# A change to a kernel

A Trainium2 kernel in Tile. Each change is traced through the code before it is run; then its result is given, and at the end why.

## The inputs

From the reference program:

~~~python
D_MODEL = 2048
BATCH = 1
SEQ = 256
DEPTH = 1
MIX_WIDTH = D_MODEL
POOL_WIDTH = MIX_WIDTH // 2
POOL_WINDOWS = (2, 4, 8, 16)
POOL_GROUP = POOL_WIDTH // len(POOL_WINDOWS)
ATTN_WIDTH = MIX_WIDTH - POOL_WIDTH
HEAD_DIM = 128
N_HEADS = ATTN_WIDTH // HEAD_DIM
DILATED_PATTERNS = ((128, 1), (512, 4), (2048, 16))
MAX_WINDOW = max(w for w, _ in DILATED_PATTERNS)
Q_BLOCK = 128
IN_WIDTH = POOL_WIDTH + 3 * ATTN_WIDTH
D_FF = 4 * D_MODEL
NORM_EPS = 1e-6
kernel_name = "hybrid_pool_dilated_attn_block"
_drawn_inputs = setup_inputs
def setup_inputs(seed: int = 0) -> dict:
    key = jax.random.key(seed)
    ks = jax.random.split(key, 12)
    f32 = jnp.float32
    x = jax.random.normal(ks[0], (BATCH, SEQ, D_MODEL), f32)
    norm_mix_g = 1.0 + 0.05 * jax.random.normal(ks[1], (DEPTH, D_MODEL), f32)
    w_in = jax.random.normal(ks[2], (DEPTH, D_MODEL, IN_WIDTH), f32) * D_MODEL ** -0.5
    pool_w = jax.random.normal(ks[3], (DEPTH, len(POOL_WINDOWS), POOL_GROUP, POOL_GROUP), f32) * POOL_GROUP ** -0.5
    pool_scale = 1.0 + 0.1 * jax.random.normal(ks[4], (DEPTH, POOL_WIDTH), f32)
    pool_out_norm_g = 1.0 + 0.05 * jax.random.normal(ks[5], (DEPTH, POOL_WIDTH), f32)
    attn_out_norm_g = 1.0 + 0.05 * jax.random.normal(ks[6], (DEPTH, ATTN_WIDTH), f32)
    w_out = jax.random.normal(ks[7], (DEPTH, MIX_WIDTH, D_MODEL), f32) * MIX_WIDTH ** -0.5
    norm_mlp_g = 1.0 + 0.05 * jax.random.normal(ks[8], (DEPTH, D_MODEL), f32)
    w_up = jax.random.normal(ks[9], (DEPTH, D_MODEL, D_FF), f32) * D_MODEL ** -0.5
    w_down = jax.random.normal(ks[10], (DEPTH, D_FF, D_MODEL), f32) * D_FF ** -0.5
    norm_final_g = 1.0 + 0.05 * jax.random.normal(ks[11], (D_MODEL,), f32)
    return {"x": x, "norm_mix_g": norm_mix_g, "w_in": w_in, "pool_w": pool_w,
            "pool_scale": pool_scale, "pool_out_norm_g": pool_out_norm_g,
            "attn_out_norm_g": attn_out_norm_g, "w_out": w_out, "norm_mlp_g": norm_mlp_g,
            "w_up": w_up, "w_down": w_down, "norm_final_g": norm_final_g}
def setup_inputs(seed=0):
    import zlib
    import numpy as np
    out = dict(_drawn_inputs(seed))
    spreads = {}
    factors = {}
    for name, (base, spread) in spreads.items():
        noise = np.random.default_rng([zlib.crc32(name.encode()), seed]).standard_normal(out[name].shape)
        drawn = base * np.exp(spread * noise) if base else spread * noise
        out[name] = __import__('jax').numpy.asarray(drawn.astype(out[name].dtype))
    for name, factor in factors.items():
        out[name] = (out[name] * factor).astype(out[name].dtype)
    return out
~~~

## The kernel

This version passes the check below.

~~~python
from contextlib import ExitStack
import concourse.bass as bass
import concourse.tile as tile
from concourse import mybir
from concourse._compat import with_exitstack
F32 = mybir.dt.float32
F32R = mybir.dt.float32r
AF = mybir.ActivationFunctionType
OP = mybir.AluOpType
AX = mybir.AxisListType
P = 128
S = 256
TT = S // P
D = 2048
KT = D // P
POOL = 1024
HD = 128
GROUPS = 4
GW = POOL // GROUPS
DFF = 8192
CA = 512
CB = 256
EPS = 1e-6
SCALE = HD ** -0.5
AHEAD = 4
RAW_AHEAD = 3
@with_exitstack
def hybrid_block(ctx: ExitStack, tc: tile.TileContext, xT, x, w_v, w_qkp, w_out, w_up, w_down,
                 pool_w, pool_scale, g_mix, g_cat, g_mlp, g_final, ident_in, negdist_in, lncount_in, out):
    nc = tc.nc
    ctx.enter_context(tc.manual_schedule())
    const = ctx.enter_context(tc.tile_pool(name="const", bufs=1))
    big = ctx.enter_context(tc.tile_pool(name="big", bufs=1))
    wraw = ctx.enter_context(tc.tile_pool(name="wraw", bufs=RAW_AHEAD + 1))
    wsplit = ctx.enter_context(tc.tile_pool(name="wsplit", bufs=AHEAD + 1))
    work = ctx.enter_context(tc.tile_pool(name="work", bufs=2))
    small = ctx.enter_context(tc.tile_pool(name="small", bufs=2))
    ps_acc = ctx.enter_context(tc.tile_pool(name="ps_acc", bufs=2, space=bass.MemoryType.PSUM))
    ps_tp = ctx.enter_context(tc.tile_pool(name="ps_tp", bufs=2, space=bass.MemoryType.PSUM))
    ps_at = ctx.enter_context(tc.tile_pool(name="ps_at", bufs=1, space=bass.MemoryType.PSUM))
    st = {}
    warm = const.tile([P, 1], F32, name="warm")
    nc.vector.memset(warm, 1.0)
    nc.scalar.activation(warm, warm, AF.Sqrt)
    gmix = const.tile([P, KT], F32, name="gmix")
    nc.scalar.dma_start(gmix, g_mix)
    h_op = big.tile([P, KT, 2, S], F32R, name="h_op", tag="setA")
    x_in = big.tile([P, 2, KT * S], F32, name="x_in", tag="setB")
    xt = x_in[:, 0].rearrange("p (k s) -> p k s", k=KT)
    xrows = x_in[:, 1].rearrange("p (t d) -> p t d", t=TT)
    def put(op, kt, src, gain):
        nc.scalar.activation(op[:, kt, 0], src, AF.Copy, scale=gain)
        nc.vector.scalar_tensor_tensor(op[:, kt, 1], src, gain, op[:, kt, 0].bitcast(F32),
                                       op0=OP.mult, op1=OP.subtract)
    def rsqrt_mean(ssq, n, name):
        m = small.tile([P, TT], F32, name=name + "_m", tag="rs_m")
        nc.vector.tensor_scalar(m, ssq, 1.0 / n, EPS, op0=OP.mult, op1=OP.add)
        s = small.tile([P, TT], F32, name=name + "_s", tag="rs_s")
        nc.scalar.activation(s, m, AF.Sqrt)
        r0 = small.tile([P, TT], F32, name=name + "_r0", tag="rs_r0")
        nc.vector.reciprocal(r0, s)
        t = small.tile([P, TT], F32, name=name + "_t", tag="rs_t")
        nc.vector.tensor_tensor(t, r0, r0, op=OP.mult)
        nc.vector.tensor_tensor(t, t, m, op=OP.mult)
        nc.vector.tensor_scalar(t, t, -0.5, 1.5, op0=OP.mult, op1=OP.add)
        r = const.tile([P, TT], F32, name=name)
        nc.vector.tensor_tensor(r, r0, t, op=OP.mult)
        return r
    order = []
    raws, splits, accs, tasks = {}, {}, {}, {}
    def load(t, pieces=1):
        if t >= len(order):
            return
        raws[t] = wraw.tile([P, 2048], F32, name="raw")
        n = 2048 // pieces
        for i in range(pieces):
            nc.sync.dma_start(raws[t][:, i * n:(i + 1) * n], order[t]["w"][:, i * n:(i + 1) * n])
    def split(s, pieces=1):
        t, half = divmod(s, 2)
        if t >= len(order):
            return
        src = raws[t][:, half * 1024:(half + 1) * 1024]
        hi = wsplit.tile([P, 1024], F32R, name="w_hi")
        lo = wsplit.tile([P, 1024], F32R, name="w_lo")
        splits[s] = (hi, lo)
        n = 1024 // pieces
        for i in range(pieces):
            c = slice(i * n, (i + 1) * n)
            nc.scalar.activation(hi[:, c], src[:, c], AF.Copy)
            nc.vector.tensor_tensor(lo[:, c], src[:, c], hi[:, c].bitcast(F32), op=OP.subtract)
    def products(s):
        t, half = divmod(s, 2)
        o = order[t]
        if half == 0 and o["first"]:
            accs[o["key"]] = ps_acc.tile([P, 2, 512], F32, name="acc")
        acc = accs[o["key"]]
        op = o["operand"]()
        hi, lo = splits.pop(s)
        kts = o["kts"]
        kts = kts[half * len(kts) // 2:(half + 1) * len(kts) // 2]
        for i, kt in enumerate(kts):
            first = o["first"] and half == 0 and i == 0
            last = o["last"] and half == 1 and i == len(kts) - 1
            if o["form"] == "A":
                c = slice(i * CA, (i + 1) * CA)
                for tt in range(TT):
                    q = slice(tt * P, (tt + 1) * P)
                    nc.tensor.matmul(acc[:, tt], op[:, kt, 0, q], hi[:, c], start=first, stop=False)
                    nc.tensor.matmul(acc[:, tt], op[:, kt, 0, q], lo[:, c], start=False, stop=False)
                    nc.tensor.matmul(acc[:, tt], op[:, kt, 1, q], hi[:, c], start=False, stop=last)
            else:
                for b in range(2):
                    c = slice(i * CB + b * P, i * CB + (b + 1) * P)
                    nc.tensor.matmul(acc[:, b], hi[:, c], op[:, kt].rearrange("p a s -> p (a s)"),
                                     start=first, stop=False)
                    nc.tensor.matmul(acc[:, b, S:], lo[:, c], op[:, kt, 0], start=False, stop=last)
    def add_a(w, key, kqs, operand, end):
        for n, kq in enumerate(kqs):
            order.append(dict(form="A", w=w(kq), kts=[kq * 4 + i for i in range(4)], key=key, first=n == 0,
                              last=n == len(kqs) - 1, operand=operand, end=end if n == len(kqs) - 1 else None))
    def add_b(w, key, operand, end):
        for n in range(2):
            order.append(dict(form="B", w=w(n), kts=[n * 8 + i for i in range(8)], key=key, first=n == 0,
                              last=n == 1, operand=operand, end=end if n == 1 else None))
    def at(step, f, *a):
        tasks.setdefault(step, []).append((f, a))
    def joined(key):
        acc = accs.pop(key)
        cross = work.tile([P, 2, S], F32, name="cross", tag="cross")
        nc.scalar.activation(cross, acc[:, :, S:], AF.Copy)
        z = work.tile([P, 2, S], F32, name="z", tag="z")
        nc.vector.tensor_tensor(z, acc[:, :, :S], cross, op=OP.add)
        return z
    def stat_x(tt):
        if tt == 0:
            st["ssx"] = const.tile([P, TT], F32, name="ssx")
        t = xrows[:, tt]
        nc.scalar.activation(t, t, AF.Square, accum_out=st["ssx"][:, tt:tt + 1])
    def norm_x():
        st["rx"] = rsqrt_mean(st["ssx"], D, "rx")
    def spread_rx():
        p = ps_tp.tile([P, S], F32, name="tp")
        for tt in range(TT):
            nc.tensor.transpose(p[:, tt * P:(tt + 1) * P], st["rx"][:, tt:tt + 1].to_broadcast([P, P]), ident)
        st["rrow"] = const.tile([P, S], F32, name="rrow")
        nc.vector.tensor_copy(st["rrow"], p)
    def scaled(key):
        z = joined(key)
        nc.vector.tensor_tensor(z, z, st["rrow"][:, None, :].to_broadcast([P, 2, S]), op=OP.mult)
        return z
    def evac_qk(step, key):
        z = scaled(key)
        t = work.tile([P, 2, 2, S], F32R, name=key[0] + "T", tag=key[0] + "T", bufs=2 if key[0] == "q" else 1)
        st[key] = t
        nc.scalar.activation(t[:, :, 0], z, AF.Copy)
        nc.vector.tensor_tensor(t[:, :, 1], z, t[:, :, 0].bitcast(F32), op=OP.subtract)
        if key[0] == "k":
            for i in range(2):
                h = key[1] * 2 + i
                b = step + 2 + 3 * i
                at(b, scores, h)
                at(b + 3, turn_p, h)
                at(b + 5, weigh, h)
            if key[1] == 3:
                at(step + 11, square_sums, "attn")
    def evac_v(step, key):
        acc = accs.pop(key)
        t = big.tile([P, TT, 2, CA], F32R, name="v_parts", tag="v%d" % key[1])
        st[key] = t
        for tt in range(TT):
            r = st["rx"][:, tt:tt + 1]
            nc.scalar.activation(t[:, tt, 0], acc[:, tt], AF.Copy, scale=r)
            nc.vector.scalar_tensor_tensor(t[:, tt, 1], acc[:, tt], r, t[:, tt, 0].bitcast(F32),
                                           op0=OP.mult, op1=OP.subtract)
    def scores(h):
        q, k = st["q", h // 2][:, h % 2], st["k", h // 2][:, h % 2]
        bias = work.tile([P, 384], F32, name="bias", tag="bias", bufs=1)
        nc.vector.scalar_tensor_tensor(bias, negdist, 2.0 ** -(h + 1), lncount, op0=OP.mult, op1=OP.add)
        p = ps_at.tile([P, 384], F32, name="sc", tag="sc")
        for qs, n, c in ((slice(P, 2 * P), S, slice(0, S)), (slice(0, P), P, slice(S, S + P))):
            nc.tensor.matmul(p[:, c], q[:, 0, qs], k[:, 0, :n], start=True, stop=False)
            nc.tensor.matmul(p[:, c], q[:, 0, qs], k[:, 1, :n], start=False, stop=False)
            nc.tensor.matmul(p[:, c], q[:, 1, qs], k[:, 0, :n], start=False, stop=True)
        s = work.tile([P, 384], F32, name="s", tag="s", bufs=1)
        nc.vector.scalar_tensor_tensor(s, p, SCALE, bias, op0=OP.mult, op1=OP.add)
        m = small.tile([P, TT], F32, name="m", tag="m")
        nc.vector.tensor_reduce(m[:, 1:2], s[:, :S], axis=AX.X, op=OP.max, negate=True)
        nc.vector.tensor_reduce(m[:, 0:1], s[:, S:], axis=AX.X, op=OP.max, negate=True)
        den = small.tile([P, TT], F32, name="den", tag="den")
        e = work.tile([P, 384], F32, name="e", tag="e")
        nc.scalar.activation(e[:, :S], s[:, :S], AF.Exp, bias=m[:, 1:2], accum_out=den[:, 1:2])
        nc.scalar.activation(e[:, S:], s[:, S:], AF.Exp, bias=m[:, 0:1], accum_out=den[:, 0:1])
        rden = small.tile([P, TT], F32, name="rden", tag="rden")
        nc.vector.reciprocal(rden, den)
        nc.vector.tensor_scalar(e[:, :S], e[:, :S], rden[:, 1:2], None, op0=OP.mult)
        nc.vector.tensor_scalar(e[:, S:], e[:, S:], rden[:, 0:1], None, op0=OP.mult)
        st["e", h] = e
    def turn_p(h):
        e = st.pop(("e", h))
        p = ps_tp.tile([P, 384], F32, name="tp")
        for to, of in ((0, 2), (1, 0), (2, 1)):
            nc.tensor.transpose(p[:, to * P:(to + 1) * P], e[:, of * P:(of + 1) * P], ident)
        eT = work.tile([P, 2, 384], F32R, name="eT", tag="eT", bufs=1)
        nc.scalar.activation(eT[:, 0], p, AF.Copy)
        nc.vector.tensor_tensor(eT[:, 1], p, eT[:, 0].bitcast(F32), op=OP.subtract)
        st["eT", h] = eT
    def weigh(h):
        eT = st.pop(("eT", h))
        v = st["v", h // 4]
        c = slice(h % 4 * HD, (h % 4 + 1) * HD)
        p = ps_at.tile([P, S], F32, name="pv", tag="pv")
        for kt, o, e in ((0, slice(0, S), slice(0, S)), (1, slice(P, S), slice(S, S + P))):
            nc.tensor.matmul(p[:, o], v[:, kt, 0, c], eT[:, 0, e], start=kt == 0, stop=False)
            nc.tensor.matmul(p[:, o], v[:, kt, 0, c], eT[:, 1, e], start=False, stop=False)
            nc.tensor.matmul(p[:, o], v[:, kt, 1, c], eT[:, 0, e], start=False, stop=kt == 1)
        put(y_op(), 8 + h, p, gcat[:, 8 + h:9 + h])
        squares("attn", p, 1.0, h == 0)
    def y_op():
        if "y" not in st:
            st["y"] = big.tile([P, KT, 2, S], F32R, name="y_op", tag="setB")
        return st["y"]
    def squares(name, src, scale, first):
        if first:
            st["sq", name] = const.tile([P, S], F32, name="sq_" + name)
            nc.scalar.activation(st["sq", name], src, AF.Square, scale=scale)
        else:
            t = work.tile([P, S], F32, name="sqt", tag="sqt", bufs=1)
            nc.scalar.activation(t, src, AF.Square, scale=scale)
            nc.gpsimd.tensor_tensor(st["sq", name], st["sq", name], t, op=OP.add)
    def square_sums(name):
        p = ps_tp.tile([P, TT], F32, name="tp")
        for tt in range(TT):
            nc.tensor.matmul(p[:, tt:tt + 1], st["sq", name][:, tt * P:(tt + 1) * P], ones, start=True, stop=True)
        st["r", name] = rsqrt_mean(p, POOL, "r_" + name)
    def evac_pool(step, key):
        g = key[1]
        a = u = scaled(key)
        w = 1
        for n in range(g + 1):
            b = work.tile([P, 2, S], F32, name="win", tag="cross")
            nc.vector.tensor_tensor(b[:, :, w:], a[:, :, w:], a[:, :, :S - w], op=OP.add)
            nc.vector.tensor_copy(b[:, :, :w], a[:, :, :w])
            a, w = b, 2 * w
        nc.vector.tensor_tensor(a[:, :, :w], a[:, :, :w], rpos[:, None, :w].to_broadcast([P, 2, w]), op=OP.mult)
        nc.vector.tensor_scalar(a[:, :, w:], a[:, :, w:], 1.0 / w, None, op0=OP.mult)
        nc.vector.tensor_tensor(a, a, u, op=OP.subtract)
        d = work.tile([P, 2, 2, S], F32R, name="d", tag="qT")
        nc.scalar.activation(d[:, :, 0], a, AF.Copy)
        nc.vector.tensor_tensor(d[:, :, 1], a, d[:, :, 0].bitcast(F32), op=OP.subtract)
        def mix():
            p = ps_at.tile([P, 2, S], F32, name="sc", tag="sc")
            for b in range(2):
                for k in range(2):
                    c = slice((g * 2 + k) * GW + b * P, (g * 2 + k) * GW + (b + 1) * P)
                    w_hi, w_lo = (part[:, c] for part in st["pw"])
                    nc.tensor.matmul(p[:, b], w_hi, d[:, k, 0], start=k == 0, stop=False)
                    nc.tensor.matmul(p[:, b], w_hi, d[:, k, 1], start=False, stop=False)
                    nc.tensor.matmul(p[:, b], w_lo, d[:, k, 0], start=False, stop=k == 1)
            for b in range(2):
                n = g * 2 + b
                put(y_op(), n, p[:, b], gpool[:, n:n + 1])
                squares("pool", p[:, b], psc[:, n:n + 1], n == 0)
        at(step + 4, mix)
        if g == GROUPS - 1:
            at(step + 7, square_sums, "pool")
    def h_operand():
        return h_op
    def pair(kind, n, base, f):
        add_b(lambda i: w_qkp[base + n, i], (kind, n), h_operand, f)
    for half in range(2):
        add_a(lambda kq, half=half: w_v[half, kq], ("v", half), range(4), h_operand, evac_v)
        for n in (2 * half, 2 * half + 1):
            pair("q", n, 4, evac_qk)
            pair("k", n, 8, evac_qk)
    for n in range(GROUPS):
        pair("p", n, 0, evac_pool)
    def load_rows():
        st["xr"] = [big.tile([P, D], F32, name="xr", tag="v%d" % tt) for tt in range(TT)]
        for tt in range(TT):
            nc.sync.dma_start(st["xr"][tt], x[tt * P:(tt + 1) * P, :])
    def evac_out(step, key):
        name, c = key
        acc = accs.pop(key)
        xr = st["xr"]
        cols = slice(c * CA, (c + 1) * CA)
        for tt in range(TT):
            nc.vector.scalar_tensor_tensor(xr[tt][:, cols], acc[:, tt], st["r", name][:, tt:tt + 1], xr[tt][:, cols],
                                           op0=OP.mult, op1=OP.add)
        if name == "attn":
            return
        if c == 0:
            st["x1"] = big.tile([P, KT, 2, S], F32R, name="x1_op", tag="setA")
        x1 = st["x1"]
        def turn(i):
            p = ps_tp.tile([P, 2, S], F32, name="tp")
            for b in range(2):
                k = c * 4 + 2 * i + b
                for tt in range(TT):
                    nc.tensor.transpose(p[:, b, tt * P:(tt + 1) * P], xr[tt][:, k * P:(k + 1) * P], ident)
            for b in range(2):
                k = c * 4 + 2 * i + b
                put(x1, k, p[:, b], gmlp[:, k:k + 1])
        at(step + 1, turn, 0)
        at(step + 1, turn, 1)
        at(step + 2, row_squares, "ss1", c)
        if c == 3:
            at(step + 6, norm_x1)
    def row_squares(name, c):
        if name not in st:
            st[name] = const.tile([P, TT, 4], F32, name=name)
        for tt in range(TT):
            junk = work.tile([P, CA], F32, name="junk", tag="cross")
            nc.scalar.activation(junk, st["xr"][tt][:, c * CA:(c + 1) * CA], AF.Square,
                                 accum_out=st[name][:, tt, c:c + 1])
    def row_norm(name):
        ss = small.tile([P, TT], F32, name=name + "_t", tag="ssf")
        nc.vector.tensor_reduce(ss, st[name], axis=AX.X, op=OP.add)
        return rsqrt_mean(ss, D, name + "_r")
    def norm_x1():
        r = row_norm("ss1")
        st["r1sq"] = const.tile([P, TT], F32, name="r1sq")
        nc.vector.tensor_tensor(st["r1sq"], r, r, op=OP.mult)
    n_in = 2 * len(order)
    for name, kqs in (("attn", (2, 3)), ("pool", (0, 1))):
        for c in range(4):
            add_a(lambda kq, c=c: w_out[c, kq], (name, c), kqs, y_op, evac_out)
    def evac_up(step, key):
        b, c = key[1:]
        if c == 0:
            st["act", b] = big.tile([P, KT, 2, S], F32R, name="act", tag="setB")
        act = st["act", b]
        z = joined(key)
        nc.vector.scalar_tensor_tensor(z, z, 0.0, z, op0=OP.max, op1=OP.mult)
        k = slice(2 * c, 2 * c + 2)
        nc.scalar.activation(act[:, k, 0], z, AF.Copy)
        nc.vector.tensor_tensor(act[:, k, 1], z, act[:, k, 0].bitcast(F32), op=OP.subtract)
    def evac_down(step, key):
        b, c = key[1:]
        acc = accs.pop(key)
        xr = st["xr"]
        cols = slice(c * CA, (c + 1) * CA)
        for tt in range(TT):
            nc.vector.scalar_tensor_tensor(xr[tt][:, cols], acc[:, tt], st["r1sq"][:, tt:tt + 1], xr[tt][:, cols],
                                           op0=OP.mult, op1=OP.add)
        if b == 3:
            row_squares("ss2", c)
            for tt in range(TT):
                nc.vector.tensor_tensor(xr[tt][:, cols], xr[tt][:, cols], st["gfin"][:, cols], op=OP.mult)
    for b in range(4):
        for c in range(8):
            add_b(lambda i, b=b, c=c: w_up[b * 8 + c, i], ("u", b, c), lambda: st["x1"], evac_up)
        for c in range(4):
            add_a(lambda kq, b=b, c=c: w_down[b, c, kq], ("d", b, c), range(4), lambda b=b: st["act", b], evac_down)
    def load_xT(k0, n):
        nc.sync.dma_start(xt[:, k0:k0 + n], xT[:, k0:k0 + n, :])
    def load_x(tt):
        nc.sync.dma_start(xrows[:, tt], x[tt * P:(tt + 1) * P, :])
    def put_xT(k0, n):
        for k in range(k0, k0 + n):
            put(h_op, k, xt[:, k], gmix[:, k:k + 1])
    load_xT(0, 2)
    load(0, pieces=4)
    load_xT(2, 2)
    load_xT(4, 4)
    load(1, pieces=2)
    load_xT(8, 4)
    load(2)
    load_xT(12, 4)
    load(3)
    load_x(0)
    put_xT(0, 1)
    split(0, pieces=2)
    put_xT(1, 3)
    split(1, pieces=2)
    put_xT(4, 4)
    split(2)
    split(3)
    put_xT(8, 4)
    at(0, put_xT, 12, 4)
    at(0, load_x, 1)
    at(3, stat_x, 0)
    at(5, stat_x, 1)
    at(5, norm_x)
    at(10, spread_rx)
    ident = const.tile([P, P], F32, name="ident")
    nc.gpsimd.dma_start(ident, ident_in)
    gcat = const.tile([P, KT], F32, name="gcat")
    nc.gpsimd.dma_start(gcat, g_cat)
    gmlp = const.tile([P, KT], F32, name="gmlp")
    nc.gpsimd.dma_start(gmlp, g_mlp)
    psc = const.tile([P, 8], F32, name="psc")
    nc.gpsimd.dma_start(psc, pool_scale)
    negdist = const.tile([P, 384], F32, name="negdist")
    nc.gpsimd.dma_start(negdist, negdist_in)
    lncount = const.tile([P, 384], F32, name="lncount")
    nc.gpsimd.dma_start(lncount, lncount_in)
    ones = const.tile([P, 1], F32, name="ones")
    nc.gpsimd.memset(ones, 1.0)
    rpos = const.tile([P, 16], F32, name="rpos")
    for n in range(16):
        nc.gpsimd.memset(rpos[:, n:n + 1], 1.0 / (n + 1))
    gpool = const.tile([P, 8], F32, name="gpool")
    nc.gpsimd.tensor_tensor(gpool, gcat[:, :8], psc, op=OP.mult)
    def load_pool_w():
        st["pw_raw"] = wraw.tile([P, 2048], F32, name="raw")
        nc.sync.dma_start(st["pw_raw"], pool_w)
    def split_pool_w():
        hi = big.tile([P, 2048], F32R, name="pw_hi", tag="late0")
        lo = big.tile([P, 2048], F32R, name="pw_lo", tag="late1")
        st["pw"] = hi, lo
        raw = st["pw_raw"]
        nc.scalar.activation(hi, raw, AF.Copy)
        nc.vector.tensor_tensor(lo, raw, hi.bitcast(F32), op=OP.subtract)
    def load_final():
        st["gfin"] = big.tile([P, D], F32, name="gfin", tag="late0")
        nc.gpsimd.dma_start(st["gfin"], g_final.to_broadcast([P, D]))
    at(30, load_pool_w)
    at(36, split_pool_w)
    at(n_in - 2, load_rows)
    at(n_in + 60, load_final)
    n_steps = 2 * len(order)
    for s in range(n_steps):
        split(s + AHEAD)
        if s % 2 == 0:
            load(s // 2 + RAW_AHEAD + 1)
        products(s)
        t, half = divmod(s, 2)
        if half == 1 and order[t]["end"]:
            order[t]["end"](s, order[t]["key"])
        for f, a in tasks.pop(s, ()):
            f(*a)
    for s in sorted(tasks):
        for f, a in tasks[s]:
            f(*a)
    xr = st["xr"]
    rf = row_norm("ss2")
    o = big.tile([P, D], F32, name="o", tag="late1")
    for tt in range(TT):
        for i in range(2):
            cols = slice(i * (D // 2), (i + 1) * (D // 2))
            dst = o[:, cols] if tt == 0 else xr[tt][:, cols]
            if i:
                nc.scalar.activation(dst, xr[tt][:, cols], AF.Copy, scale=rf[:, tt:tt + 1])
            else:
                nc.vector.tensor_scalar(dst, xr[tt][:, cols], rf[:, tt:tt + 1], None, op0=OP.mult)
            nc.sync.dma_start(out[tt * P:(tt + 1) * P, cols], dst)
def kernel(x, norm_mix_g, w_in, pool_w, pool_scale, pool_out_norm_g, attn_out_norm_g, w_out, norm_mlp_g,
           w_up, w_down, norm_final_g):
    import numpy as np
    import concourse.bacc as bacc
    from concourse.bass_utils import run_bass_kernel_spmd
    def tiles(w, k, c):
        rows, cols = w.shape
        return np.ascontiguousarray(
            w.reshape(rows // D, KT // k, k, P, cols // c, c).transpose(0, 4, 1, 3, 2, 5)
        ).reshape(rows // D, cols // c, KT // k, P, k * c)
    def columns(g):
        return np.ascontiguousarray(g.reshape(-1, P).T)
    i = np.arange(P)[:, None]
    dist = np.concatenate([P + i - np.arange(S)[None], i - np.arange(P)[None]], axis=1)
    count = (dist <= 128) * 1 + (dist % 4 == 0) + (dist % 16 == 0)
    count = np.where(dist >= 0, count, 0)
    lncount = np.where(count > 0, np.log(np.maximum(count, 1)), -1e30).astype(np.float32)
    x2 = np.asarray(x).reshape(S, D)
    w_in2 = np.asarray(w_in)[0]
    arrays = {
        "xT": np.ascontiguousarray(x2.T.reshape(KT, P, S).transpose(1, 0, 2)),
        "x": np.ascontiguousarray(x2),
        "w_v": tiles(w_in2[:, 3072:], 4, CA)[0],
        "w_qkp": tiles(w_in2[:, :3072], 8, CB)[0],
        "w_out": tiles(np.asarray(w_out)[0], 4, CA)[0],
        "w_up": tiles(np.asarray(w_up)[0], 8, CB)[0],
        "w_down": tiles(np.asarray(w_down)[0], 4, CA),
        "pool_w": np.ascontiguousarray(
            np.asarray(pool_w)[0].reshape(GROUPS, 2, P, GW).transpose(2, 0, 1, 3)).reshape(P, GROUPS * 2 * GW),
        "pool_scale": columns(np.asarray(pool_scale)[0]),
        "g_mix": columns(np.asarray(norm_mix_g)[0]),
        "g_cat": columns(np.concatenate([np.asarray(pool_out_norm_g)[0], np.asarray(attn_out_norm_g)[0]])),
        "g_mlp": columns(np.asarray(norm_mlp_g)[0]),
        "g_final": np.ascontiguousarray(np.asarray(norm_final_g).reshape(1, D)),
        "ident_in": np.eye(P, dtype=np.float32),
        "negdist_in": (-dist).astype(np.float32),
        "lncount_in": lncount,
    }
    nc = bacc.Bacc("TRN2", target_bir_lowering=False, num_devices=1)
    args = {n: nc.dram_tensor(n + "_dram", a.shape, mybir.dt.from_np(a.dtype), kind="ExternalInput").ap()
            for n, a in arrays.items()}
    out = nc.dram_tensor("out_dram", (S, D), F32, kind="ExternalOutput").ap()
    with tile.TileContext(nc) as tc:
        hybrid_block(tc, out=out, **args)
    r = run_bass_kernel_spmd(nc, [{n + "_dram": a for n, a in arrays.items()}], core_ids=[0])
    return r.results[0]["out_dram"].reshape(1, S, D)
~~~

## The check

Each version is built for the chip and then run in the instruction-level simulator with its race detector on. The run must end, and the outputs must be finite and agree with the reference within bounds. A version can fail by a data race, a semaphore race, a deadlock, NaN or inf, wrong values, a read of memory that it has not written, or a refusal by the build. The simulator fills memory that was never written with NaN and refuses most reads of bytes that still belong to an earlier tile. Tile gives a tile its slot at its first write; tiles of one tag take their slots in the order in which the code first writes them, while other ready work may be reordered; a deadlock over slots is found when the kernel is built.

## Change 1, to the kernel above

~~~diff
--- before.py
+++ after.py
@@ -138,6 +138,8 @@
         nc.scalar.activation(t, t, AF.Square, accum_out=st["ssx"][:, tt:tt + 1])
     def norm_x():
         st["rx"] = rsqrt_mean(st["ssx"], D, "rx")
+        st["rq"] = const.tile([P, TT], F32, name="rq")
+        nc.vector.tensor_scalar(st["rq"], st["rx"], SCALE, None, op0=OP.mult)
     def spread_rx():
         p = ps_tp.tile([P, S], F32, name="tp")
         for tt in range(TT):
@@ -149,7 +151,7 @@
         nc.vector.tensor_tensor(z, z, st["rrow"][:, None, :].to_broadcast([P, 2, S]), op=OP.mult)
         return z
     def evac_qk(step, key):
-        z = scaled(key)
+        z = scaled(key) if key[0] == "k" else joined(key)
         t = work.tile([P, 2, 2, S], F32R, name=key[0] + "T", tag=key[0] + "T", bufs=2 if key[0] == "q" else 1)
         st[key] = t
         nc.scalar.activation(t[:, :, 0], z, AF.Copy)
@@ -182,7 +184,9 @@
             nc.tensor.matmul(p[:, c], q[:, 0, qs], k[:, 1, :n], start=False, stop=False)
             nc.tensor.matmul(p[:, c], q[:, 1, qs], k[:, 0, :n], start=False, stop=True)
         s = work.tile([P, 384], F32, name="s", tag="s", bufs=1)
-        nc.vector.scalar_tensor_tensor(s, p, SCALE, bias, op0=OP.mult, op1=OP.add)
+        for tt, c in ((1, slice(0, S)), (0, slice(S, S + P))):
+            nc.vector.scalar_tensor_tensor(s[:, c], p[:, c], st["rq"][:, tt:tt + 1], bias[:, c],
+                                           op0=OP.mult, op1=OP.add)
         m = small.tile([P, TT], F32, name="m", tag="m")
         nc.vector.tensor_reduce(m[:, 1:2], s[:, :S], axis=AX.X, op=OP.max, negate=True)
         nc.vector.tensor_reduce(m[:, 0:1], s[:, S:], axis=AX.X, op=OP.max, negate=True)
@@ -265,15 +269,13 @@
             at(step + 7, square_sums, "pool")
     def h_operand():
         return h_op
-    def pair(kind, n, base, f):
-        add_b(lambda i: w_qkp[base + n, i], (kind, n), h_operand, f)
-    for half in range(2):
-        add_a(lambda kq, half=half: w_v[half, kq], ("v", half), range(4), h_operand, evac_v)
-        for n in (2 * half, 2 * half + 1):
-            pair("q", n, 4, evac_qk)
-            pair("k", n, 8, evac_qk)
-    for n in range(GROUPS):
-        pair("p", n, 0, evac_pool)
+    for kind, n in (("v", 0), ("q", 0), ("k", 0), ("p", 0), ("q", 1), ("k", 1), ("p", 1), ("v", 1),
+                    ("p", 2), ("q", 2), ("k", 2), ("p", 3), ("q", 3), ("k", 3)):
+        if kind == "v":
+            add_a(lambda kq, n=n: w_v[n, kq], ("v", n), range(4), h_operand, evac_v)
+        else:
+            base, f = {"p": (0, evac_pool), "q": (4, evac_qk), "k": (8, evac_qk)}[kind]
+            add_b(lambda i, n=base + n: w_qkp[n, i], (kind, n), h_operand, f)
     def load_rows():
         st["xr"] = [big.tile([P, D], F32, name="xr", tag="v%d" % tt) for tt in range(TT)]
         for tt in range(TT):
@@ -286,7 +288,7 @@
         for tt in range(TT):
             nc.vector.scalar_tensor_tensor(xr[tt][:, cols], acc[:, tt], st["r", name][:, tt:tt + 1], xr[tt][:, cols],
                                            op0=OP.mult, op1=OP.add)
-        if name == "attn":
+        if name == "pool":
             return
         if c == 0:
             st["x1"] = big.tile([P, KT, 2, S], F32R, name="x1_op", tag="setA")
@@ -321,7 +323,7 @@
         st["r1sq"] = const.tile([P, TT], F32, name="r1sq")
         nc.vector.tensor_tensor(st["r1sq"], r, r, op=OP.mult)
     n_in = 2 * len(order)
-    for name, kqs in (("attn", (2, 3)), ("pool", (0, 1))):
+    for name, kqs in (("pool", (0, 1)), ("attn", (2, 3))):
         for c in range(4):
             add_a(lambda kq, c=c: w_out[c, kq], (name, c), kqs, y_op, evac_out)
     def evac_up(step, key):
@@ -404,18 +406,20 @@
     def load_pool_w():
         st["pw_raw"] = wraw.tile([P, 2048], F32, name="raw")
         nc.sync.dma_start(st["pw_raw"], pool_w)
-    def split_pool_w():
-        hi = big.tile([P, 2048], F32R, name="pw_hi", tag="late0")
-        lo = big.tile([P, 2048], F32R, name="pw_lo", tag="late1")
-        st["pw"] = hi, lo
-        raw = st["pw_raw"]
-        nc.scalar.activation(hi, raw, AF.Copy)
-        nc.vector.tensor_tensor(lo, raw, hi.bitcast(F32), op=OP.subtract)
+    def split_pool_w(half):
+        if half == 0:
+            st["pw"] = (big.tile([P, 2048], F32R, name="pw_hi", tag="late0"),
+                        big.tile([P, 2048], F32R, name="pw_lo", tag="late1"))
+        c = slice(half * 1024, (half + 1) * 1024)
+        hi, lo = (part[:, c] for part in st["pw"])
+        nc.scalar.activation(hi, st["pw_raw"][:, c], AF.Copy)
+        nc.vector.tensor_tensor(lo, st["pw_raw"][:, c], hi.bitcast(F32), op=OP.subtract)
     def load_final():
         st["gfin"] = big.tile([P, D], F32, name="gfin", tag="late0")
         nc.gpsimd.dma_start(st["gfin"], g_final.to_broadcast([P, D]))
-    at(30, load_pool_w)
-    at(36, split_pool_w)
+    at(11, load_pool_w)
+    at(14, split_pool_w, 0)
+    at(16, split_pool_w, 1)
     at(n_in - 2, load_rows)
     at(n_in + 60, load_final)
     n_steps = 2 * len(order)
~~~

### Trace

1. Hunks in order.
 - `norm_x`: new const tile `rq`, [P,2], equal to `rx` times SCALE.
 - `evac_qk`: q goes through `joined`, k stays on `scaled`.
 - `scores`: one `scalar_tensor_tensor` on PSUM `p` becomes two, with `rq` columns as scalar; tags `sc`, `s`, `bias`.
 - Projection order: v0 q0 k0 p0 q1 k1 p1 v1 p2 q2 k2 p3 q3 k3; moves the use of tags `qT`, `kT`, `v0`, `v1`, `setB`, `sc`.
 - `evac_out` returns early for "pool"; the `w_out` order becomes pool, then attn.
 - `split_pool_w` is cut in two halves; load at step 11, splits at 14 and 16; tags `raw`, `late0`, `late1`.

2. Step numbers. A v entry has 4 tiles, hence 8 steps; every other entry has 2 tiles, hence 4 steps. v0 is 0-7, q0 8-11, k0 12-15, p0 16-19, q1 20-23, k1 24-27, p1 28-31, v1 32-39, p2 40-43, q2 44-47, k2 48-51, p3 52-55, q3 56-59, k3 60-63. `n_in` is 64, as before. An evacuation runs at the last step of its entry.

3. Is `rq` written before use and of the right rows? `norm_x` runs at step 5. The first `scores` is at 15+2=17. The matmul with `q[:, 0, qs]` stationary gives queries on partitions. `qs` = P..2P fills columns 0..S and is paired with tt=1; `qs` = 0..P fills S..S+P and is paired with tt=0. Row scaling commutes with the product, and SCALE is inside `rq`. One PSUM tensor input, one SBUF tensor and a [P,1] F32 scalar is a legal VectorE form; the Trainium skill allows at most one tensor input from PSUM. The two writes cover all 384 columns of `s` before the reductions. The arithmetic holds.

4. Does `pw_raw` fit the `raw` ring of 4? The sequence of first writes is 6,7,8,9,pw,10,11,12,13. pw takes tile 6's slot; tile 6 was split at steps 8 and 9 (`split(s + AHEAD)`), and the load is at 11. Tile 13, loaded at step 18, takes pw's slot; its readers are at 14 and 16. Middle: tile 11 at step 14 takes 8's, split at 12 and 13. No late reader here. The first `mix` is at 19+4=23, after both halves of `pw` are written at 14 and 16.

5. `qT`, two slots: q0(11), d0(19), q1(23), d1(31), d2(43), q2(47), d3(55), q3(59). q1 replaces q0, last read by scores(1) at 20. d1 replaces d0, read by `mix` at 23. d2 replaces q1, last read by scores(3) at 32. q2 replaces d1, read at 35. d3 replaces d2, read at 47. q3 replaces q2, last read by scores(5) at 56. Each reader is emitted earlier. `kT`, one slot: k1 at 27 against a last read at 20, k2 at 51 against 32, k3 at 63 against 56. Both rings rotate cleanly.

6. `setB`: `y_op` is first written at weigh(0), step 22. `x_in` has its last reader in `stat_x` at step 5. PSUM `sc`, one slot: scores at 17,20,29,32,53,56,65,68 and mix at 23,35,47,59 never overlap in program order, and each finishes its reads inside its own task. Nothing blocks there.

7. `v0` and `v1`, big pool with bufs=1. Each tag is used by `v_parts` and then by `xr`. The second use is `at(n_in - 2, load_rows)`, step 62, where `nc.sync.dma_start(st["xr"][tt], ...)` is the first write. Are the readers of `v_parts` past by then? `weigh` reads `st["v", h // 4]`, at k's step + 2 + 3i + 5:
 - heads 0,1: 22, 25; heads 2,3: 34, 37. `v0` is free before 62.
 - heads 4,5 (k2 at 51): 58, 61.
 - heads 6,7 (k3 at 63): 70, 73.
 So `v1` still has readers at 70 and 73 when `xr[1]` is first written at 62. In the old order k3 ended at step 47 and its last weigh was at 57.

8. Can that write simply wait? The release of `v_parts` under `v1` needs weigh(7), so the sync DMA into `xr[1]` waits for it. Follow the VectorE stream. The first `w_out` entry is now ("pool", 0), tiles 32 and 33, steps 64-67. At step 67 `evac_out` runs on VectorE, `scalar_tensor_tensor(xr[tt][:, cols], acc[:, tt], ..., xr[tt][:, cols])`, and for tt=1 reads `xr[1]`. It must wait for the DMA. Emitted later on VectorE is scores(7) at step 68, whose softmax feeds turn_p(7) at 71, whose `eT` feeds weigh(7) at 73. VectorE is strict FIFO according to the Trainium skill, and the code is under `manual_schedule`. The ring is: evac_out(67) waits for DMA `xr[1]`, which waits for release of `v1`, which waits for weigh(7), which waits for scores(7), which waits behind evac_out(67).

9. A second ring confirms it. `load(36)` is emitted on the sync queue at step 64, behind the blocked DMA. Its tile feeds products(72), which precedes weigh(7) on TensorE. That closes the same knot through the weight loads.

10. Could the read instead meet foreign bytes? A slot is handed over only after all accessors of the old tile, so weigh(6) and weigh(7) never see `xr` data; the handover just cannot happen.

11. Remaining places. `square_sums("pool")` is at 55+7=62, before its use at 67, and after mix(3) at 59. `square_sums("attn")` is at 63+11=74, after weigh(7) at 73; the attn evacuations begin at step 83. `x1_op` in `setA` is first written after the attn c=0 evacuation, and the last `h_op` read is at step 63. The last update to `xr` before `turn` is then the attn one, as needed. These stand.

12. Weighing: the arithmetic, `raw`, `qT`, `kT` and `sc` hold. The `v1` slot is requested at step 62 while reads of it lie at 70 and 73, behind work that needs the new tile. This cycle exists on every schedule that keeps engine order, so the forecast is a deadlock, most likely found while the kernel is built.

Verdict before the run: it deadlocks (chance of passing: 4 in 100).

### Result

The version deadlocked.

~~~text
DeadlockException: Deadlock detected!
Tile xr_1979 (needed by I-1981, InstDMACopy from kernel.py::282) is waiting for a slot of tag 'v1' of pool 'big' (bufs=1); all of that tag's slots are held by v_parts_1288.
If the tiles on a line above must be live at the same time, raise bufs= for their tag or give some of them another tag.
  line 493, in kernel: with tile.TileContext(nc) as tc:
~~~

## Trying a fix

Steps 7 and 8 found it: `xr_1979`, wanted by DMA I-1981, is `xr[1]` of `load_rows`, and `v_parts_1288`, sole holder of `v1` (bufs=1), is the second value tile. `xr[1]` needs a slot free by step 62; `late1` is, after mix(3) at 59, if `o` swaps to `v1`.

~~~diff
--- before.py
+++ after.py
@@ -278,5 +278,5 @@
             add_b(lambda i, n=base + n: w_qkp[n, i], (kind, n), h_operand, f)
     def load_rows():
-        st["xr"] = [big.tile([P, D], F32, name="xr", tag="v%d" % tt) for tt in range(TT)]
+        st["xr"] = [big.tile([P, D], F32, name="xr", tag=("v0", "late1")[tt]) for tt in range(TT)]
         for tt in range(TT):
             nc.sync.dma_start(st["xr"][tt], x[tt * P:(tt + 1) * P, :])
@@ -439,5 +439,5 @@
     xr = st["xr"]
     rf = row_norm("ss2")
-    o = big.tile([P, D], F32, name="o", tag="late1")
+    o = big.tile([P, D], F32, name="o", tag="v1")
     for tt in range(TT):
         for i in range(2):
~~~

`pw_lo` is last read by mix(3) at step 59, so the row load at 62 no longer depends on weigh(7). `o` takes `v1` only after the last step, long past 73. All four tiles take 8 KiB per partition, so the space total stays the same. The other rings were recounted and close no cycle; the remaining risk is a fault that the build stop hid, such as a numeric slip in the split scores. Chance of passing: 88 in 100.

The patched version passed the check.

The pass confirms that the new homes for `xr[1]` and `o` close no ring over slots and that the values agree; the patched version was not run on a chip. The patch cures the fault: the load of `xr[1]` now waits for mix(3), not weigh(7). The projection order, the `rq` scaling and the split halves all stay. A slot free by step 62 is enough for `xr[1]`, but it is not needed: the readers of the old tile may come later, so long as they neither are nor depend on work queued behind the DMA or behind a use of `xr[1]`.

## Why change 1 failed

A tile's first write waits for every reader of the tile whose slot it takes; with `bufs=1` that is the tile before it under the tag. So no such reader may be, or depend on, work queued behind that write or behind a use of the new tile. The rule rests on Tile's slot release, in-order engines and the order that `manual_schedule` fixes. `load_rows` was safe before the change because k3 ended at 47 and the last `weigh` ran at 57, before 62.

On a chip. The build stops while the instructions are being ordered, so no program exists and nothing reaches a chip.

The trace in hindsight. The forecast was right. Step 7 decided it, with readers at 70 and 73 against a first write at 62. Step 8 turned that into a ring through VectorE. Step 9 added the ring through the sync queue, and its counts hold.

The result confirms the tag, the pool and the holder, and that the build stops. It does not choose between the rings of steps 8 and 9. The patched version keeps the new projection order, the `rq` scaling and the split halves, so its pass supports the closings in steps 3 to 6 and 11.

To carry over. When a change reorders work whose tiles share the slots of a tag with a later tile, recompute the readers of the tile whose slot is taken against the step of the new tile's first write. For each reader that comes later, check whether it, or anything it depends on, is queued behind that write or behind a use of the new tile.
